# Weight loads of the dilated-attention phase merged into two-step DMAs, with their own completion semaphores

A Trainium2 kernel in raw Bass, reviewed for correctness before it was run.

## The reference

~~~python
import jax, jax.numpy as jnp
from jax import lax
import numpy as np
D_MODEL = 2048
BATCH = 1
SEQ = 256
DEPTH = 2
N_A_LAYERS = DEPTH // 2
N_B_LAYERS = DEPTH - N_A_LAYERS
MLA_HEADS = 16
Q_LORA = 512
KV_LORA = 512
QK_NOPE = 128
QK_ROPE = 64
QK_HEAD = QK_NOPE + QK_ROPE
V_HEAD = 128
MLA_WIDTH = MLA_HEADS * V_HEAD
A_IN_COLS = Q_LORA + KV_LORA + QK_ROPE + MLA_WIDTH
ROPE_THETA = 10000.0
Q_BLOCK = 128
DIL_GROUPS = ((128, 1), (512, 4), (2048, 16))
N_GROUPS = 3
DIL_HEADS = 16
DIL_HEAD_DIM = 128
DIL_WIDTH = DIL_HEADS * DIL_HEAD_DIM
B_Q_COLS = N_GROUPS * DIL_WIDTH
B_IN_COLS = B_Q_COLS + DIL_WIDTH
KV_SHARED_COLS = 2 * N_GROUPS * DIL_WIDTH
LOOKBACK = 128
BAND_BLK = 128
ALIBI_MAX = 8.0
EPS = 1e-6
NEG_INF = -1e30
kernel_name = "yoco_mla_dilated_alibi_hybrid"
def rms_norm(x, g):
    xf = x.astype(jnp.float32)
    y = xf * lax.rsqrt(jnp.mean(xf * xf, axis=-1, keepdims=True) + EPS)
    return y.astype(x.dtype) * g
def rope(x, pos):
    half = QK_ROPE // 2
    inv = ROPE_THETA ** (-jnp.arange(half, dtype=jnp.float32) / half)
    ang = pos.astype(jnp.float32)[:, None] * inv[None, :]
    cos = jnp.cos(ang)[None, :, None, :]
    sin = jnp.sin(ang)[None, :, None, :]
    x1 = x[..., :half].astype(jnp.float32)
    x2 = x[..., half:].astype(jnp.float32)
    out = jnp.concatenate([x1 * cos - x2 * sin, x2 * cos + x1 * sin], axis=-1)
    return out.astype(x.dtype)
def causal_dense_attention(q, k, v):
    B, S, H, E = q.shape
    nb = S // Q_BLOCK
    scale = E ** -0.5
    kpos = jnp.arange(S)
    def one_block(i):
        start = i * Q_BLOCK
        qb = lax.dynamic_slice_in_dim(q, start, Q_BLOCK, axis=1)
        s = jnp.einsum('bqhe,bkhe->bhqk', qb, k, preferred_element_type=jnp.float32) * scale
        qpos = start + jnp.arange(Q_BLOCK)
        s = jnp.where(kpos[None, :] <= qpos[:, None], s, NEG_INF)
        p = jax.nn.softmax(s, axis=-1)
        return jnp.einsum('bhqk,bkhd->bqhd', p.astype(v.dtype), v)
    o = lax.map(one_block, jnp.arange(nb))
    return jnp.moveaxis(o, 0, 1).reshape(B, S, H, v.shape[-1]).astype(q.dtype)
def dilated_group_attention(q, k, v, dilation, slopes):
    B, S, H, E = q.shape
    L = S // dilation
    nb = -(-L // BAND_BLK)
    Lp = nb * BAND_BLK
    def strided(a, front):
        a = a.reshape(B, L, dilation, H, E).transpose(0, 2, 1, 3, 4)
        return jnp.pad(a, ((0, 0), (0, 0), (front, Lp - L), (0, 0), (0, 0)))
    qs = strided(q, 0).reshape(B, dilation, nb, BAND_BLK, H, E)
    kp = strided(k, BAND_BLK)
    vp = strided(v, BAND_BLK)
    def band(a):
        prev = a[:, :, :Lp].reshape(B, dilation, nb, BAND_BLK, H, E)
        cur = a[:, :, BAND_BLK:].reshape(B, dilation, nb, BAND_BLK, H, E)
        return jnp.concatenate([prev, cur], axis=3)
    kb, vb = band(kp), band(vp)
    s = jnp.einsum('brnqhe,brnkhe->brnhqk', qs, kb, preferred_element_type=jnp.float32)
    rel = jnp.arange(BAND_BLK)[:, None] + BAND_BLK - jnp.arange(2 * BAND_BLK)[None, :]
    key_n = (jnp.arange(nb)[:, None] - 1) * BAND_BLK + jnp.arange(2 * BAND_BLK)[None, :]
    valid = ((rel >= 0) & (rel <= LOOKBACK))[None] & (key_n >= 0)[:, None, :]
    alibi = -slopes[:, None, None] * (dilation * rel).astype(jnp.float32)[None]
    s = jnp.where(valid[None, None, :, None], s * (E ** -0.5) + alibi[None, None, None], NEG_INF)
    m = jnp.max(s, axis=-1, keepdims=True)
    p = jnp.exp(s - m)
    den = jnp.sum(p, axis=-1)
    o = jnp.einsum('brnhqk,brnkhe->brnqhe', p.astype(v.dtype), vb, preferred_element_type=jnp.float32)
    o = o / jnp.moveaxis(den, 3, 4)[..., None]
    lse = jnp.moveaxis(m[..., 0] + jnp.log(den), 3, 4)
    def unstrided(a):
        a = a.reshape((B, dilation, Lp) + a.shape[4:])[:, :, :L]
        return jnp.swapaxes(a, 1, 2).reshape((B, S) + a.shape[3:])
    return unstrided(o), unstrided(lse)
def mla_layer(h, ln, w_in, ln_q, w_q_up, ln_kv, w_kv_up, g_q, g_k, w_o):
    B, S, _ = h.shape
    u = rms_norm(h, ln) @ w_in
    c_q = u[..., :Q_LORA]
    c_kv = u[..., Q_LORA:Q_LORA + KV_LORA]
    k_pe = u[..., Q_LORA + KV_LORA:Q_LORA + KV_LORA + QK_ROPE]
    gate = u[..., Q_LORA + KV_LORA + QK_ROPE:]
    q = (rms_norm(c_q, ln_q) @ w_q_up).reshape(B, S, MLA_HEADS, QK_HEAD)
    kv = (rms_norm(c_kv, ln_kv) @ w_kv_up).reshape(B, S, MLA_HEADS, QK_NOPE + V_HEAD)
    v = kv[..., QK_NOPE:]
    k = jnp.concatenate([kv[..., :QK_NOPE],
                         jnp.broadcast_to(k_pe[:, :, None, :], (B, S, MLA_HEADS, QK_ROPE))], axis=-1)
    q = rms_norm(q, g_q)
    k = rms_norm(k, g_k)
    pos = jnp.arange(S)
    q = jnp.concatenate([q[..., :QK_NOPE], rope(q[..., QK_NOPE:], pos)], axis=-1)
    k = jnp.concatenate([k[..., :QK_NOPE], rope(k[..., QK_NOPE:], pos)], axis=-1)
    o = causal_dense_attention(q, k, v).reshape(B, S, MLA_WIDTH)
    return h + (o * jax.nn.silu(gate)) @ w_o
def shared_kv(h, ln, w_kv, g_k):
    B, S, _ = h.shape
    u = (rms_norm(h, ln) @ w_kv).reshape(B, S, 2, N_GROUPS, DIL_HEADS, DIL_HEAD_DIM)
    k = rms_norm(u[:, :, 0], g_k[:, None, :])
    v = u[:, :, 1]
    return k, v
def dilated_layer(h, k_sh, v_sh, ln, w_in, g_q, w_o):
    B, S, _ = h.shape
    u = rms_norm(h, ln) @ w_in
    q_all = u[..., :B_Q_COLS].reshape(B, S, N_GROUPS, DIL_HEADS, DIL_HEAD_DIM)
    gate = u[..., B_Q_COLS:]
    slopes = 2.0 ** (-ALIBI_MAX * jnp.arange(1, DIL_HEADS + 1, dtype=jnp.float32) / DIL_HEADS)
    outs, lses = [], []
    for g, (_, dil) in enumerate(DIL_GROUPS):
        q = rms_norm(q_all[:, :, g], g_q[g])
        o_g, lse_g = dilated_group_attention(q, k_sh[:, :, g], v_sh[:, :, g], dil, slopes)
        outs.append(o_g)
        lses.append(lse_g)
    wts = jax.nn.softmax(jnp.stack(lses, axis=-1), axis=-1)
    o = jnp.einsum('bshge,bshg->bshe', jnp.stack(outs, axis=3), wts)
    o = o.astype(h.dtype).reshape(B, S, DIL_WIDTH)
    return h + (o * jax.nn.silu(gate)) @ w_o
def setup_inputs(seed: int = 0) -> dict:
    key = jax.random.key(seed)
    ks = jax.random.split(key, 20)
    f32 = jnp.float32
    def w(k, shape, fan_in):
        return jax.random.normal(k, shape, f32) * (fan_in ** -0.5)
    def gain(k, shape):
        return 1.0 + 0.02 * jax.random.normal(k, shape, f32)
    nA, nB = N_A_LAYERS, N_B_LAYERS
    return {
        "x": jax.random.normal(ks[0], (BATCH, SEQ, D_MODEL), f32),
        "a_ln": gain(ks[1], (nA, D_MODEL)),
        "a_w_in": w(ks[2], (nA, D_MODEL, A_IN_COLS), D_MODEL),
        "a_ln_q": gain(ks[3], (nA, Q_LORA)),
        "a_w_q_up": w(ks[4], (nA, Q_LORA, MLA_HEADS * QK_HEAD), Q_LORA),
        "a_ln_kv": gain(ks[5], (nA, KV_LORA)),
        "a_w_kv_up": w(ks[6], (nA, KV_LORA, MLA_HEADS * (QK_NOPE + V_HEAD)), KV_LORA),
        "a_q_norm": gain(ks[7], (nA, QK_HEAD)),
        "a_k_norm": gain(ks[8], (nA, QK_HEAD)),
        "a_w_o": w(ks[9], (nA, MLA_WIDTH, D_MODEL), MLA_WIDTH),
        "kv_ln": gain(ks[10], (D_MODEL,)),
        "kv_w": w(ks[11], (D_MODEL, KV_SHARED_COLS), D_MODEL),
        "kv_k_norm": gain(ks[12], (N_GROUPS, DIL_HEAD_DIM)),
        "b_ln": gain(ks[13], (nB, D_MODEL)),
        "b_w_in": w(ks[14], (nB, D_MODEL, B_IN_COLS), D_MODEL),
        "b_q_norm": gain(ks[15], (nB, N_GROUPS, DIL_HEAD_DIM)),
        "b_w_o": w(ks[16], (nB, DIL_WIDTH, D_MODEL), DIL_WIDTH),
    }
def reference(x, a_ln, a_w_in, a_ln_q, a_w_q_up, a_ln_kv, a_w_kv_up, a_q_norm, a_k_norm, a_w_o,
              kv_ln, kv_w, kv_k_norm, b_ln, b_w_in, b_q_norm, b_w_o):
    h = x
    k_sh, v_sh = None, None
    for layer in range(DEPTH):
        if layer < N_A_LAYERS:
            i = layer
            h = mla_layer(h, a_ln[i], a_w_in[i], a_ln_q[i], a_w_q_up[i], a_ln_kv[i], a_w_kv_up[i],
                          a_q_norm[i], a_k_norm[i], a_w_o[i])
        else:
            if layer == N_A_LAYERS:
                k_sh, v_sh = shared_kv(h, kv_ln, kv_w, kv_k_norm)
            j = layer - N_A_LAYERS
            h = dilated_layer(h, k_sh, v_sh, b_ln[j], b_w_in[j], b_q_norm[j], b_w_o[j])
    return h
_drawn_inputs = setup_inputs
def setup_inputs(seed=0):
    import zlib
    import numpy as np
    out = dict(_drawn_inputs(seed))
    spreads = {}
    factors = {'a_ln': 8.0,
     'a_ln_q': 8.0,
     'a_ln_kv': 8.0,
     'a_q_norm': 8.0,
     'a_k_norm': 8.0,
     'kv_ln': 8.0,
     'kv_k_norm': 8.0,
     'b_ln': 8.0,
     'b_q_norm': 8.0}
    for name, (base, spread) in spreads.items():
        noise = np.random.default_rng([zlib.crc32(name.encode()), seed]).standard_normal(out[name].shape)
        drawn = base * np.exp(spread * noise) if base else spread * noise
        out[name] = __import__('jax').numpy.asarray(drawn.astype(out[name].dtype))
    for name, factor in factors.items():
        out[name] = (out[name] * factor).astype(out[name].dtype)
    return out
~~~

## The kernel before

This version passed the check below.

Parts that the change does not touch are left out, as marked.

~~~python
from contextlib import ExitStack
import numpy as np
import concourse.bass as bass
from concourse import mybir
F32 = mybir.dt.float32
F32R = mybir.dt.float32r
ALU = mybir.AluOpType
ACT = mybir.ActivationFunctionType
AX_X = mybir.AxisListType.X
P = 128
SEQ = 256
D = 2048
KC = D // P
TILES = SEQ // P
HEADS = 16
PAIRS = HEADS // 2
LORA = 512
LC = LORA // P
ROPE = 64
HALF = ROPE // 2
QK = P + ROPE
GROUPS = 3
EPS = 1e-6
NEG = -1e30
RING = 4
WARM = 3
LOW_0 = 13
STEP = 2 * 512
SET_UPS = 3 + 2
MLA_STEPS = 8
Q_STEP = 2 * 384
B_STEPS = 40
OUT_STEPS = 32
IN_STEPS = 2 * 8 + 1
MLA_0 = IN_STEPS
OUT_A_0 = MLA_0 + MLA_STEPS * PAIRS
B_0 = OUT_A_0 + OUT_STEPS
OUT_B_0 = B_0 + B_STEPS * PAIRS
LAST = OUT_B_0 + OUT_STEPS
B_QUARTERS = B_STEPS // 2
# ... lines 41 to 44 left out
OUT_FILLS = 4
OUT_ORDER = [(j, q) for j in (0, 1) for q in range(7)] + [(0, 7), (1, 7)] + [(j, q) for j in (2, 3) for q in range(8)]
OUT_FILL_END = [max(k for k, (j, _) in enumerate(OUT_ORDER) if j == fill) for fill in range(OUT_FILLS)]
Q01, K01, K2V0, V12, Q2GATE = range(5)
B_CHAINS = [(Q01, 3, 4), (K01, 7, 4), (K2V0, 11, 2), (Q2GATE, 19, 2)]
MLA_CHAIN_0 = 2
B_CHAIN_0 = MLA_CHAIN_0 + 2 * PAIRS
UNITS = 4
# ... lines 53 to 58 left out
def mla_prob_round(i, u):
    return mla_round(i, (1 if isinstance(i, int) and i == PAIRS else 2) + u)
def mla_units(i, s, later):
    return [(i - back, back % 2, stage, s + 8 * (back - 1) - 3 - stage)
# ... lines 63 to 68 left out
B_LAST_SLOTS = [0, 1, 3, 5, 7, 9, 10, 11, 12]
def token_order():
    return np.arange(SEQ).reshape(P, TILES).T.reshape(-1)
GAIN_COLS = {}
# ... lines 73 to 77 left out
N_GAINS = _at
CONST_COLS = {}
# ... lines 80 to 85 left out
N_MLA_CONSTS = CONST_COLS["sin"][1]
N_PHASE = 2 * TILES * 512
assert _at <= N_PHASE
def build_program(nc, xT, x_tok, identity, consts, alibis, gains, w_in, w_pe, w_kv, w_gate, w_q, w_out_a, w_b, w_out_b, outT):
    ctx = ExitStack()
    with ctx:
        def sb(name, shape, dt=F32):
            return ctx.enter_context(nc.sbuf_tensor(name, shape, dt))
        def sem(name):
            return ctx.enter_context(nc.semaphore(name))
        def split_pair(name, shape):
            return sb(name + "_hi", shape, F32R), sb(name + "_lo", shape, F32R)
        raw = sb("raw", [P, RING, STEP])
        w = split_pair("w", [P, RING, STEP])
        res = sb("res", [P, KC, SEQ])
        xa = split_pair("xa", [P, KC, SEQ])
# ... lines 102 to 134 left out
        den_inv = sb("den_inv", [P, UNITS])
        acc = ctx.enter_context(nc.psum_tensor("acc", [P, 2, TILES, 512], F32))
        score = ctx.enter_context(nc.psum_tensor("score", [P, 512], F32))
        turn = ctx.enter_context(nc.psum_tensor("turn", [P, 512], F32))
        pv_bank = ctx.enter_context(nc.psum_tensor("pv_bank", [P, 512], F32))
        og_bank = ctx.enter_context(nc.psum_tensor("og_bank", [P, 512], F32))
        pv = pv_bank[:, 0:P]
        ogT = og_bank[:, 0:P]
        x_sum = [bank[:, P:P + 1] for bank in (pv_bank, og_bank)]
        def cst(name):
            a, b = CONST_COLS[name]
            return phase[:, a:b]
        def gn(name):
            a, b = GAIN_COLS[name]
            return gain[:, a:b]
        causal = cst("causal")
        alibi = phase[:].rearrange("p (h t k) -> p h t k", h=2, t=TILES)
        cos = cst("cos").rearrange("p (t d) -> p t d", t=TILES)
        sin = cst("sin").rearrange("p (t d) -> p t d", t=TILES)
        ropes = cst("ropes").rearrange("p (w m k) -> p w m k", w=2, m=4)
        rot, rot_a, rot_b = (cst(n).rearrange("p (t u d) -> p t u d", t=TILES, u=2)
                             for n in ("rot", "rot_a", "rot_b"))
        k_pe = cst("k_pe").rearrange("p (t d) -> p t d", t=TILES)
        def even_odd(x):
            return x.rearrange("p c (m t) -> p c t m", t=TILES)
        def squares_of(j):
            return rows[:, j % 2].rearrange("p t (a k) -> p (t a) k", a=2)
        tok_parts = [rows[:, 0].rearrange("p t k -> p (t k)"), rows[:, 1].rearrange("p t k -> p (t k)"),
                     kT[:, 0:D // 2], qT[:, 0:D // 2]]
        def reduced(j):
            return prob[:, j // 2, (j % 2) * SEQ:(j % 2 + 1) * SEQ]
        pe_T = og[0:ROPE].rearrange("p a k -> p (a k)")
        x_loaded = [sem(f"x_loaded{j}") for j in range(4)]
        x_first = sem("x_first")
        x_first_ready = sem("x_first_ready")
        first_full = sem("first_full")
        first_hi = sem("first_hi")
        first_lo = sem("first_lo")
        warm_set = sem("warm_set")
        tok_loaded = [sem(f"tok_loaded{m}") for m in range(2 * TILES)]
        tok_squares = sem("tok_squares")
        tok_sums = sem("tok_sums")
        gains_loaded = sem("gains_loaded")
        loaded = sem("loaded")
        raw_full = [sem(f"raw_full{s}") for s in range(RING)]
        hi_ready = sem("hi_ready")
        lo_ready = [sem("lo_dve"), sem("lo_pool")]
        lat_hi = sem("lat_hi")
        x_hi = sem("x_hi")
        o_hi = sem("o_hi")
        slot_used = sem("slot_used")
        set_up = sem("set_up")
        x_ready = sem("x_ready")
        xb_ready = sem("xb_ready")
        x_squares = sem("x_squares")
        x_reduced = sem("x_reduced")
        x_sums = sem("x_sums")
        x_mean = sem("x_mean")
        x_scaled = sem("x_scaled")
        r_ready = sem("r_ready")
        r_half_ready = sem("r_half_ready")
        h_half = sem("h_half")
        h_ready = sem("h_ready")
        squares = sem("squares")
        sums = sem("sums")
        means = sem("means")
        rms_ready = sem("rms_ready")
        rows_ready = sem("rows_ready")
        turn_full = sem("turn_full")
        turn_read = sem("turn_read")
        rot_step = sem("rot_step")
        pe_T_ready = sem("pe_T_ready")
        pe_turned = sem("pe_turned")
        pe_ready = sem("pe_ready")
        pe_sums = sem("pe_sums")
        pe_rotated = sem("pe_rotated")
        pe_squares = sem("pe_squares")
        v_act = sem("v_act")
        v_dve = sem("v_dve")
        tables = sem("tables")
        gate_tanh = sem("gate_tanh")
        gate_step = sem("gate_step")
        gate_done = sem("gate_done")
        scored = sem("scored")
        mask_done = sem("mask_done")
        top_ready = sem("top_ready")
        prob_ready = sem("prob_ready")
        den_ready = sem("den_ready")
        pv_ready = sem("pv_ready")
        og_ready = sem("og_ready")
        og_turned = sem("og_turned")
        o_ready = sem("o_ready")
        mask_begun = sem("mask_begun")
        store_begun = sem("store_begun")
        alibi_ready = sem("alibi_ready")
        stored = sem("stored")
        def latent_bank(c, k):
            return og_bank if (c, k) == (1, 1) else turn
        def step_count(n, static_n):
            return n if isinstance(n, int) else n[0] * n[1] + static_n
        def low_of(n, static_n):
            if static_n < LOW_0:
                return lo_ready[static_n % 2], static_n // 2 + 1
            return lo_ready[0], step_count(n, static_n) - (LOW_0 // 2 - 1)
        block = ctx.enter_context(nc.Block())
        @block.sync
        def _(sp):
            sp.dma_start(gain[:], gains).then_inc(gains_loaded, 16)
            def load_x(j):
                sp.dma_start(res[:, 4 * j:4 * j + 4], xT[:, 4 * j:4 * j + 4]).then_inc(x_loaded[j], 16)
            def load(n, static_n, src, width):
                s = static_n % RING
                if static_n >= RING:
                    signal, count = low_of(n - RING if isinstance(n, int) else n, static_n - RING)
                    sp.wait_ge(signal, count)
                sp.dma_start(raw[:, s, 0:width], src).then_inc(raw_full[s], 16)
            sp.dma_start(res[:, 0:2], xT[:, 0:2]).then_inc(x_first, 16)
            sp.dma_start(raw[:, 0, 0:STEP // 2], w_in[0, :, 0:STEP // 2]).then_inc(first_full, 16)
            sp.dma_start(raw[:, 0, STEP // 2:STEP], w_in[0, :, STEP // 2:STEP]).then_inc(raw_full[0], 16)
            sp.dma_start(res[:, 2:4], xT[:, 2:4]).then_inc(x_loaded[0], 16)
            for n in range(2 * 8):
                if n:
                    load(n, n, w_in[n], STEP)
                if 4 <= n < 4 + 2 * TILES:
                    sp.dma_start(tok_parts[n - 4], x_tok[n - 4]).then_inc(tok_loaded[n - 4], 16)
                if n in (1, 2, 3):
                    load_x(n)
                if n == 3:
                    sp.dma_start(ident[:], identity).then_inc(loaded, 16)
                    sp.dma_start(phase[:, 0:N_MLA_CONSTS], consts).then_inc(loaded, 16)
            load(16, 16, w_pe, KC * ROPE)
            with sp.Fori(0, PAIRS) as i:
                for k in range(2):
                    load((i, MLA_STEPS), MLA_0 + k, w_kv[i, k], STEP)
                for k in range(4):
                    load((i, MLA_STEPS), MLA_0 + 2 + k, w_gate[i, k], STEP)
                for k in range(2):
                    load((i, MLA_STEPS), MLA_0 + 6 + k, w_q[i, k], Q_STEP)
            with sp.Fori(0, OUT_STEPS // 8) as j:
                for q in range(8):
                    load((j, 8), OUT_A_0 + q, w_out_a[j, q], STEP)
            with sp.Fori(0, PAIRS) as i:
                for s in range(B_STEPS):
                    load((i, B_STEPS), B_0 + s, w_b[i, s], STEP)
            with sp.Fori(0, OUT_STEPS // 8) as j:
                for q in range(8):
                    load((j, 8), OUT_B_0 + q, w_out_b[j, q], STEP)
            for j in range(OUT_FILLS):
                sp.wait_ge(h_half, OUT_FILLS + j + 1)
                sp.dma_start(outT[:, 4 * j:4 * j + 2], res[:, 4 * j:4 * j + 2]).then_inc(stored, 16)
                sp.wait_ge(h_ready, OUT_FILLS + j + 1)
                sp.dma_start(outT[:, 4 * j + 2:4 * j + 4], res[:, 4 * j + 2:4 * j + 4]).then_inc(stored, 16)
            sp.wait_ge(stored, 32 * OUT_FILLS)
        @block.gpsimd
        def _(pool):
            nc.gpsimd.memset(mhalf[:], -0.5).then_inc(set_up, 1)
            nc.gpsimd.memset(ones[:], 1.0).then_inc(set_up, 1)
            nc.gpsimd.memset(half[:], 0.5).then_inc(set_up, 1)
            for q_rope in q_ropes:
                nc.gpsimd.memset(q_rope, 0.0).then_inc(set_up, 1)
            pool.wait_ge(set_up, SET_UPS)
            def lows(n, static_n, width=STEP):
                s = static_n % RING
                pool.wait_ge(hi_ready, step_count(n, static_n) + 1)
                nc.gpsimd.tensor_tensor(w[1][:, s, 0:width], raw[:, s, 0:width], w[0][:, s, 0:width].bitcast(F32),
                                        ALU.subtract).then_inc(lo_ready[1], 1)
            def stream_rms(g):
                pool.wait_ge(x_mean, g + 1)
                nc.gpsimd.tensor_tensor(r[:], x_ms[:], mhalf[:, 0:TILES], ALU.pow).then_inc(r_ready, 1)
            def chain(c, width):
                pool.wait_ge(means, c + 1)
                nc.gpsimd.tensor_tensor(rms[:, 0:width], ms[:, 0:width], mhalf[:, 0:width], ALU.pow)\
                    .then_inc(rms_ready, 1)
            lows(1, 1)
            lows(3, 3)
            for n in range(IN_STEPS):
                if n == 7:
                    stream_rms(0)
                    chain(0, TILES)
                if n == 15:
                    chain(1, TILES)
                if n + 4 < LOW_0 and n % 2:
                    lows(n + 4, n + 4)
            with pool.Fori(0, PAIRS) as i:
                for s in range(MLA_STEPS):
                    if s == 1:
                        chain(i * 2 + MLA_CHAIN_0, 2 * TILES)
                    if s == 7:
                        chain(i * 2 + (MLA_CHAIN_0 + 1), 2 * TILES)
            pool.wait_ge(loaded, 48)
            pool.sem_inc(alibi_ready, 1)
            def b_pair(i, attend):
                for s in range(B_QUARTERS):
                    if not attend and s == 2:
                        stream_rms(1)
                    for k, (_, at, units) in enumerate(B_CHAINS):
                        if s == at:
                            chain(i * 4 + (B_CHAIN_0 + k), units * TILES)
                    if attend and s == 13:
                        halve(i - 1)
            def halve(i):
                pool.wait_ge(mask_done, i * UNITS + (B_UNIT_0 + UNITS))
                nc.gpsimd.tensor_tensor(phase[:], phase[:], half[:].broadcast_to([P, N_PHASE]), ALU.mult)\
                    .then_inc(alibi_ready, 1)
            b_pair(0, False)
            with pool.Fori(1, PAIRS) as i:
                b_pair(i, True)
        @block.scalar
        def _(act):
            def highs(n, static_n, width=STEP, count=2):
                for k in range(count):
                    m = n + k if isinstance(n, int) else n
                    sn = static_n + k
                    s = sn % RING
                    if sn >= RING:
                        act.wait_ge(slot_used, step_count(m, sn) - (RING - 1))
                    if isinstance(m, int):
                        act.wait_ge(raw_full[s], 16 * (m // RING + 1))
                    else:
                        act.wait_ge(raw_full[s], m[0] * (16 * m[1] // RING) + 16 * (sn // RING + 1))
                    nc.scalar.activation(w[0][:, s, 0:width], raw[:, s, 0:width], ACT.Copy).then_inc(hi_ready, 1)
            def token_squares(m):
                act.wait_ge(tok_loaded[m], 16)
                nc.scalar.activation(tok_parts[m], tok_parts[m], ACT.Square, accum_out=tok_ss[:, m:m + 1])\
                    .then_inc(tok_squares, 1)
            def stream_squares(j):
                if j >= 2:
                    act.wait_ge(x_reduced, j - 1)
                nc.scalar.activation(squares_of(j), res[:, 4 * j:4 * j + 4], ACT.Square).then_inc(x_squares, 1)
            def half_r(g):
                act.wait_ge(r_ready, g + 1)
                nc.scalar.activation(r_half[:], r[:], ACT.Copy, scale=0.5).then_inc(r_half_ready, 1)
            def chain_squares(c, buf, steps, pair, width):
                act.wait_ge(slot_used, steps)
                nc.scalar.activation(rows[:, buf, :, 0:width], acc[:, pair, :, 0:width], ACT.Square)\
                    .then_inc(squares, 1)
            def turned(rnd, dst, width, g=None):
                act.wait_ge(turn_full, rnd + 1)
                if g is None:
                    last = nc.scalar.activation(dst, turn[:, 0:width], ACT.Copy)
                else:
                    last = nc.scalar.activation(dst, turn[:, 0:width], ACT.Copy, scale=g)
                last.then_inc(turn_read, 1)
            def latent_highs(c, k):
                ln = gn("ln_kv" if c == 0 else "ln_q")
                act.wait_ge(turn_full, 2 * c + k + 1)
                for m in range(2):
                    last = nc.scalar.activation(lat[0][:, c, 2 * k + m], latent_bank(c, k)[:, m * SEQ:(m + 1) * SEQ],
                                                ACT.Copy, scale=ln[:, 2 * k + m:2 * k + m + 1])
                last.then_inc(lat_hi, 1)
            def unit_exp(U, u, width):
                act.wait_ge(top_ready, U + 1)
                nc.scalar.activation(prob[:, u % 2, 0:width], prob[:, u % 2, 0:width], ACT.Exp,
                                     bias=top_neg[:, u:u + 1], accum_out=den[:, u:u + 1])\
                    .then_inc(prob_ready, 1)
            def unit_turned(rnd, u, width):
                turned(rnd, probT[:, 0:width], width)
            def unit_store(U, i, u):
                act.wait_ge(og_turned, U + 1)
                act.sem_inc(store_begun, 1)
                nc.scalar.activation(oT[0][:, bass.ds(i * 2 + u // 2, 1), (u % 2) * P:(u % 2 + 1) * P].rearrange(
                    "p a k -> p (a k)"), ogT, ACT.Copy).then_inc(o_hi, 1)
            act.wait_ge(first_full, 16)
            nc.scalar.activation(w[0][:, 0, 0:STEP // 2], raw[:, 0, 0:STEP // 2], ACT.Copy).then_inc(first_hi, 1)
            act.wait_ge(raw_full[0], 16)
            nc.scalar.activation(w[0][:, 0, STEP // 2:STEP], raw[:, 0, STEP // 2:STEP], ACT.Copy).then_inc(hi_ready, 1)
            highs(1, 1, count=3)
            act.wait_ge(gains_loaded, 16)
            for n in range(IN_STEPS):
                if 3 <= n < 3 + 2 * TILES:
# ... lines 405 to 412 left out
                if n == 16:
                    act.wait_ge(slot_used, IN_STEPS)
                    nc.scalar.activation(pe_T, acc[0:ROPE, 0, 0, 0:SEQ], ACT.Copy).then_inc(pe_T_ready, 1)
                highs(n + 4, n + 4, KC * ROPE if n + 4 == 16 else STEP, count=1)
            latent_highs(1, 0)
            latent_highs(1, 1)
            act.wait_ge(pe_turned, 1)
            for t in range(TILES):
                last = nc.scalar.activation(k_pe[:, t], score[:, t * ROPE:(t + 1) * ROPE], ACT.Copy,
# ... lines 422 to 427 left out
            def gate_tanhs(steps, par, pair, col=0):
                act.wait_ge(slot_used, steps)
                for t in range(TILES):
                    last = nc.scalar.activation(gate[:, par, t], acc[:, pair, t, col:col + 2 * P], ACT.Tanh,
# ... lines 432 to 438 left out
            def mla_keys_turned(par, rnd):
                base = par * 768
                act.wait_ge(turn_full, rnd + 1)
                nc.scalar.activation(kT[:, base:base + 512], turn[:], ACT.Copy, scale=gn("k_nope"))
                nc.scalar.activation(kT[:, base + 512:base + 768], og_bank[:, P:P + SEQ], ACT.Copy)\
                    .then_inc(turn_read, 1)
            def mla_queries_turned(par, rnd):
                act.wait_ge(turn_full, rnd + 1)
                nc.scalar.activation(qT[:, par * 512:(par + 1) * 512], turn[:], ACT.Copy, scale=gn("q_nope"))
                for h in range(2):
# ... lines 449 to 460 left out
            def mla_pair(i, par, later):
                for s in range(MLA_STEPS):
                    if s == 1:
                        mla_keys(i, par)
                    if s == 7:
                        chain_squares(i * 2 + (MLA_CHAIN_0 + 1), (MLA_CHAIN_0 + 1) % 2, i * MLA_STEPS + (MLA_0 + 8),
                                      (par + MLA_FILL_0 + 2) % 2, 384)
                    if s == 2 and later:
                        mla_queries_turned(1 - par, mla_round(i, 0))
                    if s == 3:
                        mla_keys_turned(par, mla_round(i, 1) if later else 4)
                    mla_attend(i, s, later)
                    if s == 5:
                        gate_tanhs(i * MLA_STEPS + (MLA_0 + 6), par, (par + MLA_FILL_0 + 1) % 2)
                    highs((i, MLA_STEPS), MLA_0 + 4 + s, Q_STEP if s in (2, 3) else STEP, count=1)
            mla_pair(0, 0, 0)
            mla_pair(1, 1, 1)
            with act.Fori(0, (PAIRS - 2) // 2) as t:
                mla_pair(t * 2 + 2, 0, 2)
                mla_pair(t * 2 + 3, 1, 2)
            for k in range(OUT_STEPS):
# ... lines 482 to 484 left out
                if k == 10:
                    act.wait_ge(mask_done, UNITS * PAIRS)
                    act.dma_start(phase[:], alibis).then_inc(loaded, 16)
                if k in (16, 17, 24):
                    j = (16, 17, 24).index(k)
                    act.wait_ge(h_ready, j + 1)
                    stream_squares(j)
                highs(OUT_A_0 + 4 + k, OUT_A_0 + 4 + k, count=1)
            def b_fill(i, par, f):
                return i * B_STEPS + (B_0 + 8 * (f + 1)), (B_FILL_0 + par + f) % 2
            def b_attend(i, s):
                if s == 1:
                    turned(b_round(i, 0), qT[:, 1024:1536], 512, q_gain[:, 2:3])
                for stage, u in b_units(s):
                    U = (i - 1) * UNITS + (B_UNIT_0 + u)
# ... lines 500 to 505 left out
            def b_pair(i, par, attend):
                for s in range(B_QUARTERS):
                    highs((i, B_STEPS), B_0 + 4 + 2 * s, count=1)
                    if not attend and s == 0:
                        act.wait_ge(h_ready, OUT_FILLS)
                        stream_squares(3)
                    if not attend and s == 3:
                        half_r(1)
                    if attend:
# ... lines 515 to 536 left out
                    if s == 15:
                        n, pair = b_fill(i, par, V12)
                        act.wait_ge(slot_used, n)
                        nc.scalar.activation(v[:, 256:768], acc[:, pair, 0], ACT.Copy, scale=r[:, 0:1])\
                            .then_inc(v_act, 1)
                    if s == 19:
                        n, pair = b_fill(i, par, Q2GATE)
                        chain_squares(i * 4 + (B_CHAIN_0 + 3), 1, n, pair, 256)
                        gate_tanhs(n, 0, pair, 2 * P)
                    highs((i, B_STEPS), B_0 + 5 + 2 * s, count=1)
            q_gain = gn("q_group")
            b_pair(0, 0, False)
            b_pair(1, 1, True)
            with act.Fori(0, (PAIRS - 2) // 2) as t:
                b_pair(t * 2 + 2, 0, True)
                b_pair(t * 2 + 3, 1, True)
            for k in range(OUT_STEPS):
                if k in B_LAST_SLOTS:
                    b_attend(PAIRS, B_LAST_SLOTS.index(k))
                if k < OUT_STEPS - 4:
                    highs(OUT_B_0 + 4 + k, OUT_B_0 + 4 + k, count=1)
        @block.vector
        def _(dve):
            def lows(n, static_n, width=STEP):
                if static_n < LOW_0 and static_n % 2:
                    return
                s = static_n % RING
                dve.wait_ge(hi_ready, step_count(n, static_n) + 1)
                nc.vector.tensor_tensor(w[1][:, s, 0:width], raw[:, s, 0:width], w[0][:, s, 0:width].bitcast(F32),
                                        ALU.subtract).then_inc(lo_ready[0], 1)
            def scaled_stream(dst, ln, j, k, view=lambda x: x, first=0, chunks=4):
                at = slice(4 * j + first, 4 * j + first + chunks)
                src = view(res[:, at])
                hi, lo = (d[:, at] if src.shape[2] == SEQ else d[:, at].rearrange("p c (t m) -> p c t m", t=TILES)
                          for d in dst)
                g = gn(ln)[:, at]
                g_all = g.rearrange("p (c k) -> p c k", k=1) if src.shape[2] == SEQ \
                    else g.rearrange("p (c k m) -> p c k m", k=1, m=1)
                nc.vector.tensor_tensor(hi, src, g_all.broadcast_to(src.shape), ALU.mult).then_inc(x_hi, 1)
                dve.wait_ge(x_hi, k + 1)
# ... lines 577 to 581 left out
            def latent_lows(c, k):
                ln = gn("ln_kv" if c == 0 else "ln_q")
                dve.wait_ge(lat_hi, 2 * c + k + 1)
                for m in range(2):
# ... lines 586 to 639 left out
            def unit_mask(U, u, bias, width, iteration=None):
                dve.wait_ge(scored, U + 1)
                if iteration is not None and u == 0:
                    dve.wait_ge(alibi_ready, iteration + 1)
                dve.sem_inc(mask_begun, 1)
# ... lines 645 to 674 left out
            dve.wait_ge(first_hi, 1)
            nc.vector.tensor_tensor(w[1][:, 0, 0:STEP // 2], raw[:, 0, 0:STEP // 2],
                                    w[0][:, 0, 0:STEP // 2].bitcast(F32), ALU.subtract).then_inc(first_lo, 1)
            dve.wait_ge(hi_ready, 1)
            nc.vector.tensor_tensor(w[1][:, 0, STEP // 2:STEP], raw[:, 0, STEP // 2:STEP],
                                    w[0][:, 0, STEP // 2:STEP].bitcast(F32), ALU.subtract).then_inc(lo_ready[0], 1)
            dve.wait_ge(x_loaded[0], 16)
            scaled_stream(xa, "a_ln", 0, 1, first=2, chunks=2).then_inc(x_ready, 1)
# ... lines 683 to 721 left out
            for n in range(8, IN_STEPS):
# ... lines 723 to 726 left out
                if n == 16:
                    latent_rows(1)
                lows(n + 4, n + 4, KC * ROPE if n + 4 == 16 else STEP)
            latent_lows(1, 0)
            latent_lows(1, 1)
# ... lines 732 to 797 left out
            def mla_pair(i, par, later):
                for s in range(MLA_STEPS):
                    if s == 2:
                        mla_key_rows(i, par)
                    mla_attend(i, par, s, later)
                    if s == 0 and later:
                        mla_query_rows(i - 1, 1 - par)
                        mla_query_rotate(i - 1)
# ... lines 806 to 809 left out
                    if s == 7:
                        mla_query_sums(i)
                    lows((i, MLA_STEPS), MLA_0 + 4 + s, Q_STEP if s in (2, 3) else STEP)
            mla_pair(0, 0, 0)
            mla_pair(1, 1, 1)
# ... lines 815 to 817 left out
            def add_stream(j, step_0, fill_0, h_0):
                dve.wait_ge(slot_used, step_0 + OUT_FILL_END[j] + 1)
                for a in range(2):
                    at = res[:, 4 * j + 2 * a:4 * j + 2 * a + 2]
                    add = acc[:, (fill_0 + j) % 2, a]
                    if h_0:
                        at, add = even_odd(at), add.rearrange("p (b t m) -> p b t m", b=2, t=TILES)
                    else:
                        add = add.rearrange("p (b k) -> p b k", b=2)
                    nc.vector.tensor_tensor(at, add, at, ALU.add).then_inc((h_half, h_ready)[a], 1)
# ... lines 828 to 843 left out
            def b_attend(i, s, par_before):
                if s == 0:
                    b_rows(i - 1, par_before, 3)
                for stage, u in b_units(s):
                    U = (i - 1) * UNITS + (B_UNIT_0 + u)
# ... lines 849 to 864 left out
            def b_pair(i, par, attend):
                for s in range(B_QUARTERS):
                    lows((i, B_STEPS), B_0 + 4 + 2 * s)
                    if not attend and s == 0:
                        scaled_stream(xa, "kv_ln", OUT_FILLS - 1, 12, even_odd).then_inc(x_ready, 1)
                        stream_reduce(OUT_FILLS - 1)
                    if not attend and s == 2:
                        stream_mean()
                    if attend:
# ... lines 874 to 879 left out
                    if s == 15:
                        dve.wait_ge(slot_used, i * B_STEPS + (B_0 + 32))
                        nc.vector.tensor_scalar(v[:, 768 + 256:2 * 768], acc[:, (B_FILL_0 + par + V12) % 2, 1], r[:, 1:2],
                                                None, ALU.mult).then_inc(v_dve, 1)
                    if s == 19:
                        gates(i + PAIRS, gate[:, 0], (B_FILL_0 + par + Q2GATE) % 2, 2 * P)
                    lows((i, B_STEPS), B_0 + 5 + 2 * s)
            b_pair(0, 0, False)
            b_pair(1, 1, True)
# ... lines 889 to 891 left out
            for k in range(OUT_STEPS):
                if k in B_LAST_SLOTS:
                    b_attend(PAIRS, B_LAST_SLOTS.index(k), 1)
                if k in OUT_FILL_END:
                    add_stream(OUT_FILL_END.index(k), OUT_B_0, OUT_B_FILL_0, OUT_FILLS)
                if k < OUT_STEPS - 4:
                    lows(OUT_B_0 + 4 + k, OUT_B_0 + 4 + k)
        @block.tensor
        def _(pe):
            def use_step(n, static_n):
                signal, count = low_of(n, static_n)
                pe.wait_ge(signal, count)
                return static_n % RING
            def three(out, x, y, start, stop, **more):
                for k, (a, b) in enumerate(((0, 0), (0, 1), (1, 0))):
                    last = nc.tensor.matmul(out, x(a), y(b), start=start and k == 0, stop=stop and k == 2, **more)
                return last
            def project(n, static_n, count, pair, x, chunk_0, chunks, width, start, stop):
                for m in range(count):
                    slot = use_step(n + m if isinstance(n, int) else n, static_n + m) if static_n else 0
                    for k in range(chunks):
                        if static_n == 0:
                            pe.wait_ge(*((first_lo, 1), (lo_ready[0], 1))[k])
                        first, final = m == 0 and k == 0, m == count - 1 and k == chunks - 1
                        for t in range(TILES):
                            last = three(acc[:, pair, t, 0:width],
                                         lambda a: x[a][:, chunk_0 + m * chunks + k, t * P:(t + 1) * P],
                                         lambda b: w[b][:, slot, k * width:(k + 1) * width],
                                         start and first, stop and final)
                    last.then_inc(slot_used, 1)
            def stream_sums():
# ... lines 923 to 928 left out
            def turn_rows(rnd, blocks):
                if not isinstance(rnd, int) or rnd:
                    pe.wait_ge(turn_read, rnd)
                for src, col in blocks:
# ... lines 933 to 951 left out
            def latent_turn(c, k):
                if k == 0:
                    pe.wait_ge(rows_ready, c + 1)
                if latent_bank(c, k) is turn and 2 * c + k:
                    pe.wait_ge(turn_read, 2 * c + k)
                for m in range(2):
# ... lines 958 to 965 left out
            for n in range(IN_STEPS - 1):
                c, m = n // 8, n % 8
                if n == 0:
                    pe.wait_ge(x_first_ready, 1)
                elif c == 0:
                    pe.wait_ge(x_ready, m // 2 + 1)
                project(n, n, 1, c, xa, 2 * m, 2, LORA, m == 0, m == 7)
# ... lines 973 to 976 left out
            n = IN_STEPS - 1
            slot = use_step(n, n)
            pe.wait_ge(rows_ready, 1)
            for c in range(KC):
                last = three(acc[0:ROPE, 0, 0, 0:SEQ], lambda a: w[a][:, slot, c * ROPE:(c + 1) * ROPE],
                             lambda b: xa[b][:, c], c == 0, c == KC - 1)
            last.then_inc(slot_used, 1)
# ... lines 984 to 1016 left out
            def mla_attend(i, par, s, later):
                for pair, back, stage, u in mla_units(i, s, later):
                    rnd = mla_prob_round(i if back else i - 1, u)
                    U = pair * UNITS + u
                    if stage == 3:
# ... lines 1022 to 1032 left out
            def mla_pair(i, par, later):
                n = (i, MLA_STEPS)
                fill = par + MLA_FILL_0
                for s in range(MLA_STEPS):
                    if s == 0:
                        if later:
                            pe.wait_ge(gate_step, i)
                        else:
                            pe.wait_ge(rows_ready, 2)
                    if s == 2:
# ... lines 1043 to 1047 left out
                    if s < 2:
                        project(n, MLA_0 + s, 1, fill % 2, latents[0], 2 * s, 2, 512, s == 0, s == 1)
                    elif s < 6:
                        project(n, MLA_0 + s, 1, (fill + 1) % 2, xa, 4 * (s - 2), 4, 256, s == 2, s == 5)
                    else:
                        project(n, MLA_0 + s, 1, fill % 2, latents[1], 2 * (s - 6), 2, 384, s == 6, s == 7)
                    if s == 2 and later:
                        mla_queries_turned(i, par, mla_round(i, 0))
                    mla_attend(i, par, s, later)
                    if s == 3:
                        mla_turn(i * 2 + MLA_CHAIN_0, MLA_CHAIN_0 % 2, mla_round(i, 1) if later else 4, og_bank)
            latents = [tuple(x[:, c] for x in lat) for c in range(2)]
            mla_pair(0, 0, 0)
# ... lines 1061 to 1064 left out
            def out_projection(step_0, fill_0, before, h_0, units, attend):
                for at, (j, q) in enumerate(OUT_ORDER):
                    n = fill_0 + j
                    if q == 0:
                        if j >= 2:
                            pe.wait_ge(h_ready, h_0 + j - 1)
                        else:
                            for signal, value in before[j]:
                                pe.wait_ge(signal, value)
                    m = step_0 + at
                    s = use_step(m, m)
# ... lines 1076 to 1091 left out
            B_X = {Q01: xb, K01: xa, K2V0: xa, V12: xa, Q2GATE: xb}
# ... lines 1093 to 1111 left out
            def b_attend(i, s):
                if s == 1:
                    b_turn(i - 1, 3, b_round(i, 0), 0)
                for stage, u in b_units(s):
                    U = (i - 1) * UNITS + (B_UNIT_0 + u)
# ... lines 1117 to 1198 left out
def kernel(**inputs):
# ... lines 1200 to 1243 left out
    args = [nc.dram_tensor(k, x.shape, mybir.dt.from_np(x.dtype), kind="ExternalInput").ap()
            for k, x in arrays.items()]
    args.append(nc.dram_tensor("out_T", (P, KC, SEQ), F32, kind="ExternalOutput").ap())
# ... lines 1247 to 1250 left out
~~~

## The change

The dilated layer streams 40 weight steps per head pair through a four-slot ring, one DMA per step. The change loads steps 1 to 38 of each pair as 19 two-slot DMAs and keeps steps 0 and 39 single, because the phase starts at ring slot 1 and a two-slot load must not wrap. Larger transfers spread the fixed DMA cost over more bytes. Four new semaphores count the new loads, `raw_of` maps a step to its semaphore and count, and the later output projection subtracts the 320 steps that no longer raise `raw_full`.

~~~diff
--- before.py
+++ after.py
@@ -176,8 +176,11 @@
         tok_sums = sem("tok_sums")
         gains_loaded = sem("gains_loaded")
         loaded = sem("loaded")
         raw_full = [sem(f"raw_full{s}") for s in range(RING)]
+        raw_first_full = sem("raw_first_full")
+        raw_last_full = sem("raw_last_full")
+        raw_two_full = [sem(f"raw_two_full{s}") for s in range(2)]
         hi_ready = sem("hi_ready")
         lo_ready = [sem("lo_dve"), sem("lo_pool")]
         lat_hi = sem("lat_hi")
         x_hi = sem("x_hi")
@@ -231,8 +234,16 @@
         def latent_bank(c, k):
             return og_bank if (c, k) == (1, 1) else turn
         def step_count(n, static_n):
             return n if isinstance(n, int) else n[0] * n[1] + static_n
+        def raw_of(n, static_n):
+            i, s = (n[0], static_n - B_0) if not isinstance(n, int) else divmod(n - B_0, B_STEPS)
+            if s == 0:
+                return raw_first_full, i + 1
+            if s == B_STEPS - 1:
+                return raw_last_full, i + 1
+            two = (s - 1) // 2
+            return raw_two_full[two % 2], i * (B_STEPS // 4 - two % 2) + (two // 2 + 1)
         def low_of(n, static_n):
             if static_n < LOW_0:
                 return lo_ready[static_n % 2], static_n // 2 + 1
             return lo_ready[0], step_count(n, static_n) - (LOW_0 // 2 - 1)
@@ -273,10 +284,16 @@
             with sp.Fori(0, OUT_STEPS // 8) as j:
                 for q in range(8):
                     load((j, 8), OUT_A_0 + q, w_out_a[j, q], STEP)
             with sp.Fori(0, PAIRS) as i:
-                for s in range(B_STEPS):
-                    load((i, B_STEPS), B_0 + s, w_b[i, s], STEP)
+                for s in [0, *range(1, B_STEPS - 1, 2), B_STEPS - 1]:
+                    slot, count = (B_0 + s) % RING, 1 if s in (0, B_STEPS - 1) else 2
+                    signal, value = low_of((i, B_STEPS), B_0 + s + count - 1 - RING)
+                    sp.wait_ge(signal, value)
+                    full = raw_first_full if s == 0 else raw_last_full if s == B_STEPS - 1 else \
+                        raw_two_full[(s - 1) // 2 % 2]
+                    sp.dma_start(raw[:, slot:slot + count], w_b[i, s:s + count].rearrange("s p k -> p s k"))\
+                        .then_inc(full, 16)
             with sp.Fori(0, OUT_STEPS // 8) as j:
                 for q in range(8):
                     load((j, 8), OUT_B_0 + q, w_out_b[j, q], STEP)
             for j in range(OUT_FILLS):
@@ -347,10 +364,13 @@
                     sn = static_n + k
                     s = sn % RING
                     if sn >= RING:
                         act.wait_ge(slot_used, step_count(m, sn) - (RING - 1))
-                    if isinstance(m, int):
-                        act.wait_ge(raw_full[s], 16 * (m // RING + 1))
+                    if B_0 <= sn < OUT_B_0 and (not isinstance(m, int) or m < OUT_B_0):
+                        signal, value = raw_of(m, sn)
+                        act.wait_ge(signal, value * 16)
+                    elif isinstance(m, int):
+                        act.wait_ge(raw_full[s], 16 * ((m if m < B_0 else m - (OUT_B_0 - B_0)) // RING + 1))
                     else:
                         act.wait_ge(raw_full[s], m[0] * (16 * m[1] // RING) + 16 * (sn // RING + 1))
                     nc.scalar.activation(w[0][:, s, 0:width], raw[:, s, 0:width], ACT.Copy).then_inc(hi_ready, 1)
             def token_squares(m):
~~~

## The check

The check is the build for the chip, then a run in the instruction-level simulator with its race detector on. The run must end, and the outputs must be finite and agree with the reference within bounds. The ways it can end:

A. it passes
B. a data race: two accesses to the same memory (SBUF, PSUM or DRAM) that nothing orders, a PSUM bank conflict among them
C. a semaphore race: a wait that different increments can meet, or an increment or clear that is not ordered with a wait and can change what the wait sees
D. deadlock or hang: instructions wait on each other for ever, whether the build finds the cycle, the simulator stops, or the run times out
E. NaN or inf turns up in an output or on the way
F. wrong values: finite, but they differ from the reference by more than the check allows
G. a read of memory that was never written or still holds another tile's data, or an access out of bounds
H. the build refuses the kernel: no space, an operand or instruction that the hardware rules do not allow, or a check of the builder such as low-precision accumulation
I. the chip stops the program with an error

## The review, before the run

The constants are `MLA_0` = 17, `OUT_A_0` = 81, `B_0` = 113, `OUT_B_0` = 433 and `RING` = 4.

**Slots.** `B_0` % 4 is 1, so step 0 takes slot 1. Steps (1,2) take slots 2–3, (3,4) take 0–1, and so on to (37,38) in 2–3; step 39 takes slot 0. No pair wraps. Safe.

**Reuse of raw.** A load waits for `low_of((i, B_STEPS), B_0 + s + count - 1 - RING)`, the low of the later old occupant. The vector engine issues lows in order, and each low follows its high, so both slots are free. Safe.

**New wait edge.** A pair starting at s now needs low s-3 instead of s-4. That low is the vector engine's next ring step and needs nothing from a later high. This adds no cycle.

**Semaphore sharing.** `raw_two_full[0]` serves slots 2–3 and `raw_two_full[1]` slots 0–1. The next DMA on either starts only after the previous data was awaited, raised and lowered, so two DMAs never share a semaphore in flight. Safe.

**Counts for s in 0..39.** There are 19 pairs per trip, 10 on `raw_two_full[0]` and 9 on `[1]`. The expression `i * (B_STEPS // 4 - two % 2) + (two // 2 + 1)` matches them.

**Entry to the phase.** `highs(OUT_A_0 + 4 + k, ...)` with k = 28..31 passes ints 113..116. `divmod` gives s = 0..3, which is correct.

**Output projection ints.** Before the phase slot 1 has 28 increments and slot 0 has 29. An int m of 433 would give (433-320)//4+1 = 29, and 436 would give 30. The offset is right.

**Shapes.** `w_b[i, s:s + count].rearrange("s p k -> p s k")` matches `raw[:, slot:slot + count]`. Arithmetic and dtypes are unchanged.

**Tuple steps beyond 39: the least trusted place.** The scalar engine runs four steps ahead. `b_pair` calls `highs((i, B_STEPS), B_0 + 4 + 2 * s, count=1)` and `B_0 + 5 + 2 * s` for s up to 19, so the static step runs from `B_0+4` to `B_0+43`. The old formula was linear in the step and crossed into the next pair correctly.

`raw_of` takes `(n[0], static_n - B_0)` for a tuple and does not wrap at `B_STEPS`. Its s can therefore be 40..43, which should mean steps 0..3 of pair i+1. The guard `B_0 <= sn < OUT_B_0` admits them, since 153..156 are below 433.

For pair 0 and s = 40, neither special case matches. `two` = 19, so the result is `raw_two_full[1]` with count 0*9 + 10, a wait for 160. The correct answer is `raw_first_full` with count 2, a wait for 32.

Pair 0 raises `raw_two_full[1]` nine times, to 144. The tenth increment is pair 1's load of steps (3,4), global steps 156–157.
- That load waits for `low_of((1, 40), B_0 + 3 + 2 - 1 - 4)`: `lo_ready[0]` >= 153-5 = 148, the low of step 153.
- The low of step 153 waits for `hi_ready` >= 154, the high of step 153.
- The high of step 153 is the scalar instruction standing behind the wait for 160.

The cycle is closed: scalar waits for the DMA, sync for the vector engine, and the vector engine for scalar. The tensor engine then stops for want of the low of step 153. This happens in quarter 18 of the first pair, before any output is stored.

The last pair has the same defect: its s = 40..43 are output-projection steps that raise `raw_full`, yet it would wait on the pair semaphores.

Up to the stall all reads follow a full wait, so no race, unwritten read or wrong value should be reported earlier. The build has no scheduler that would see this cycle; the simulator should stop with every engine waiting.

Chances: A 3%, B 1%, C 2%, D 90%, E 0%, F 1%, G 1%, H 2%, I 0%.

Forecast: D.

## The result

The version deadlocked.

~~~text
DeadlockException: Deadlock detected!
simulate(): machine quiescent with 46 timeline(s) still parked — deadlock:
  core 0 I-10224: parked on SemWait { wait: SyncWait { sync_type: semaphore, id: 127, ant_name: Some("lo_dve"), wait_mode: sem_ge_reg, wait_value: None, wait_reg: Some("SP_tmp_264") }, receive_overhead_ns: 0 }
  core 0 I-1376: parked on SemWait { wait: SyncWait { sync_type: semaphore, id: 125, ant_name: Some("raw_two_full1"), wait_mode: sem_ge_imm, wait_value: Some(160), wait_reg: None }, receive_overhead_ns: 8 }
  core 0 I-1378: parked on DeviceAcquire { device: Engine { engine: Activation, component: WAIT_STAGE }, role: OTHER, parts: DeviceParts { mask: 65535, mode: 0 } }
  core 0 I-3446: parked on SemWait { wait: SyncWait { sync_type: semaphore, id: 126, ant_name: Some("hi_ready"), wait_mode: sem_ge_imm, wait_value: Some(154), wait_reg: None }, receive_overhead_ns: 7 }
  core 0 I-3448: parked on DeviceAcquire { device: Engine { engine: DVE, component: WAIT_STAGE }, role: OTHER, parts: DeviceParts { mask: 65535, mode: 0 } }
  core 0 I-3450: parked on DeviceAcquire { device: Engine { engine: DVE, component: WAIT_STAGE }, role: OTHER, parts: DeviceParts { mask: 65535, mode: 0 } }
  core 0 I-3452: parked on DeviceAcquire { device: Engine { engine: DVE, component: WAIT_STAGE }, role: OTHER, parts: DeviceParts { mask: 65535, mode: 0 } }
  core 0 I-3454: parked on DeviceAcquire { device: Engine { engine: DVE, component: WAIT_STAGE }, role: OTHER, parts: DeviceParts { mask: 65535, mode: 0 } }
  core 0 I-562: parked on SemWait { wait: SyncWait { sync_type: semaphore, id: 147, ant_name: Some("means"), wait_mode: sem_ge_imm, wait_value: Some(22), wait_reg: None }, receive_overhead_ns: 35 }
  core 0 I-564: parked on DeviceAcquire { device: Engine { engine: Pool, component: WAIT_STAGE }, role: OTHER, parts: DeviceParts { mask: 65535, mode: 0 } }
  core 0 I-7101: parked on DeviceAcquire { device: Engine { engine: PE, component: WAIT_STAGE }, role: OTHER, parts: DeviceParts { mask: 65535, mode: 0 } }
  core 0 I-7101: parked on SemWait { wait: SyncWait { sync_type: semaphore, id: 127, ant_name: Some("lo_dve"), wait_mode: sem_ge_imm, wait_value: Some(148), wait_reg: None }, receive_overhead_ns: 29 }
  core 0 I-7102: parked on DeviceAcquire { device: Engine { engine: PE, component: WAIT_STAGE }, role: OTHER, parts: DeviceParts { mask: 65535, mode: 0 } }
  core 0 I-7103: parked on DeviceAcquire { device: Engine { engine: PE, component: WAIT_STAGE }, role: OTHER, parts: DeviceParts { mask: 65535, mode: 0 } }
[cut]
~~~

## The repair

A later version passed the same check. Against the failing version:

~~~diff
--- before.py
+++ after.py
@@ -171,19 +171,19 @@
         first_hi = sem("first_hi")
         first_lo = sem("first_lo")
         warm_set = sem("warm_set")
         tok_loaded = [sem(f"tok_loaded{m}") for m in range(2 * TILES)]
         tok_squares = sem("tok_squares")
         tok_sums = sem("tok_sums")
         gains_loaded = sem("gains_loaded")
         loaded = sem("loaded")
         raw_full = [sem(f"raw_full{s}") for s in range(RING)]
-        raw_first_full = sem("raw_first_full")
+        raw_fifth_full = sem("raw_fifth_full")
         raw_last_full = sem("raw_last_full")
         raw_two_full = [sem(f"raw_two_full{s}") for s in range(2)]
         hi_ready = sem("hi_ready")
         lo_ready = [sem("lo_dve"), sem("lo_pool")]
         lat_hi = sem("lat_hi")
         x_hi = sem("x_hi")
         o_hi = sem("o_hi")
         slot_used = sem("slot_used")
         set_up = sem("set_up")
@@ -230,25 +230,37 @@
         mask_begun = sem("mask_begun")
         store_begun = sem("store_begun")
         alibi_ready = sem("alibi_ready")
         stored = sem("stored")
         def latent_bank(c, k):
             return og_bank if (c, k) == (1, 1) else turn
         def step_count(n, static_n):
             return n if isinstance(n, int) else n[0] * n[1] + static_n
         def raw_of(n, static_n):
-            i, s = (n[0], static_n - B_0) if not isinstance(n, int) else divmod(n - B_0, B_STEPS)
-            if s == 0:
-                return raw_first_full, i + 1
+            slot = static_n % RING
+            if static_n < B_0:
+                if isinstance(n, int):
+                    return raw_full[slot], n // RING + 1
+                return raw_full[slot], n[0] * (n[1] // RING) + (static_n // RING + 1)
+            earlier = (B_0 - 1 - slot) // RING + 1
+            if isinstance(n, int) and n >= OUT_B_0:
+                return raw_full[slot], earlier + PAIRS + (n - OUT_B_0) // RING + 1
+            i, s = divmod(n - B_0, B_STEPS) if isinstance(n, int) else (n[0], static_n - B_0)
+            if s >= B_STEPS:
+                return raw_full[slot], i + (earlier + 2)
+            if s < RING:
+                return raw_full[slot], i + (earlier + 1)
+            if s == RING:
+                return raw_fifth_full, i + 1
             if s == B_STEPS - 1:
                 return raw_last_full, i + 1
-            two = (s - 1) // 2
-            return raw_two_full[two % 2], i * (B_STEPS // 4 - two % 2) + (two // 2 + 1)
+            two = (s - RING - 1) // 2
+            return raw_two_full[two % 2], i * (9 - two % 2) + (two // 2 + 1)
         def low_of(n, static_n):
             if static_n < LOW_0:
                 return lo_ready[static_n % 2], static_n // 2 + 1
             return lo_ready[0], step_count(n, static_n) - (LOW_0 // 2 - 1)
         block = ctx.enter_context(nc.Block())
         @block.sync
         def _(sp):
             sp.dma_start(gain[:], gains).then_inc(gains_loaded, 16)
             def load_x(j):
@@ -279,24 +291,23 @@
                     load((i, MLA_STEPS), MLA_0 + k, w_kv[i, k], STEP)
                 for k in range(4):
                     load((i, MLA_STEPS), MLA_0 + 2 + k, w_gate[i, k], STEP)
                 for k in range(2):
                     load((i, MLA_STEPS), MLA_0 + 6 + k, w_q[i, k], Q_STEP)
             with sp.Fori(0, OUT_STEPS // 8) as j:
                 for q in range(8):
                     load((j, 8), OUT_A_0 + q, w_out_a[j, q], STEP)
             with sp.Fori(0, PAIRS) as i:
-                for s in [0, *range(1, B_STEPS - 1, 2), B_STEPS - 1]:
-                    slot, count = (B_0 + s) % RING, 1 if s in (0, B_STEPS - 1) else 2
+                for s in [*range(RING + 1), *range(RING + 1, B_STEPS - 1, 2), B_STEPS - 1]:
+                    slot, count = (B_0 + s) % RING, 2 if RING < s < B_STEPS - 1 else 1
                     signal, value = low_of((i, B_STEPS), B_0 + s + count - 1 - RING)
                     sp.wait_ge(signal, value)
-                    full = raw_first_full if s == 0 else raw_last_full if s == B_STEPS - 1 else \
-                        raw_two_full[(s - 1) // 2 % 2]
+                    full, _ = raw_of((i, B_STEPS), B_0 + s)
                     sp.dma_start(raw[:, slot:slot + count], w_b[i, s:s + count].rearrange("s p k -> p s k"))\
                         .then_inc(full, 16)
             with sp.Fori(0, OUT_STEPS // 8) as j:
                 for q in range(8):
                     load((j, 8), OUT_B_0 + q, w_out_b[j, q], STEP)
             for j in range(OUT_FILLS):
                 sp.wait_ge(h_half, OUT_FILLS + j + 1)
                 sp.dma_start(outT[:, 4 * j:4 * j + 2], res[:, 4 * j:4 * j + 2]).then_inc(stored, 16)
                 sp.wait_ge(h_ready, OUT_FILLS + j + 1)
@@ -359,25 +370,20 @@
         @block.scalar
         def _(act):
             def highs(n, static_n, width=STEP, count=2):
                 for k in range(count):
                     m = n + k if isinstance(n, int) else n
                     sn = static_n + k
                     s = sn % RING
                     if sn >= RING:
                         act.wait_ge(slot_used, step_count(m, sn) - (RING - 1))
-                    if B_0 <= sn < OUT_B_0 and (not isinstance(m, int) or m < OUT_B_0):
-                        signal, value = raw_of(m, sn)
-                        act.wait_ge(signal, value * 16)
-                    elif isinstance(m, int):
-                        act.wait_ge(raw_full[s], 16 * ((m if m < B_0 else m - (OUT_B_0 - B_0)) // RING + 1))
-                    else:
-                        act.wait_ge(raw_full[s], m[0] * (16 * m[1] // RING) + 16 * (sn // RING + 1))
+                    signal, value = raw_of(m, sn)
+                    act.wait_ge(signal, value * 16)
                     nc.scalar.activation(w[0][:, s, 0:width], raw[:, s, 0:width], ACT.Copy).then_inc(hi_ready, 1)
             def token_squares(m):
                 act.wait_ge(tok_loaded[m], 16)
                 nc.scalar.activation(tok_parts[m], tok_parts[m], ACT.Square, accum_out=tok_ss[:, m:m + 1])\
                     .then_inc(tok_squares, 1)
             def stream_squares(j):
                 if j >= 2:
                     act.wait_ge(x_reduced, j - 1)
                 nc.scalar.activation(squares_of(j), res[:, 4 * j:4 * j + 4], ACT.Square).then_inc(x_squares, 1)
~~~

## Which parts matter

Each of these was run through the same check:

- only the part of the repair at lines 288 to 293 (from `for s in [0, *range(1, B_STEPS - 1, 2), B_STEPS - 1]:`) of the failing version: failed with a semaphore race ("SemaphoreRace: Activation (I-1250) waits for semaphore $124 raw_two_full0 >= 16, which can be met by SP (I-263) (incremented it to 16) and also by SP (I-271) (incremented it to 32): on hardware the wait may pass after either.")
- only the part of the repair at lines 368 to 374 (from `if B_0 <= sn < OUT_B_0 and (not isinstance(m, int) or m < OUT_B_0):`) of the failing version: was refused by the build ("ValueError: I-603: sem-ge-imm wait on semaphore #125 (raw_two_full1) compares with -400, which the hardware reads as unsigned 4294966896. A wait value must be between 0 and 2147483647. /   line 1263, in kernel: got = run_bass_kernel_spmd(nc, [arrays], core_ids=[0]).results[0]["out_T"]")
- the repair without its part at lines 368 to 374 (from `if B_0 <= sn < OUT_B_0 and (not isinstance(m, int) or m < OUT_B_0):`) of the failing version: failed with a data race ("RaceCondition: Single-core race (core 0) / READ(raw) without proper synchronization with prior op WRITE(raw) that updates raw_full1 to 608, but this READ only waited on raw_full1 >= 592. The prior op is SDMA packets on HWDGE queue of SP (qSPDynamicHW) engines 0,1,2,3,4,5,6,7,8,9,10,11,12,13,14,15 (#314 on engine 0). / Prior Instruction I-480 :  SP DMACopy out=[dt.float32@raw_set+1024:[[4096, 128], [1, 1024]], R64[SP_bcreg0_lo:SP_bcreg0_hi]] in=[dt.float32@in_w_out_b_set:R[SP_tmp_478][[1024, 128], [1, 1024]], R64[SP_bcreg0_lo:SP_bcreg0_hi]] queue=qSPDynam")

## Why

**The lines at fault.** The scalar engine runs four ring steps ahead. In `b_pair` it calls `highs((i, B_STEPS), B_0 + 4 + 2 * s, count=1)` and the same with `B_0 + 5`, for s up to 19. The static step therefore reaches `B_0 + 43`.

The new helper takes `(n[0], static_n - B_0)` for a tuple and never carries 40..43 into the next pair. The old count, `m[0] * (16 * m[1] // RING) + 16 * (sn // RING + 1)`, was linear in the step and crossed the boundary correctly.

**The arithmetic.** In quarter 18 of pair 0 the scalar engine reaches global step 153, which is step 0 of pair 1. `raw_of` sees s = 40, so `two` is 19. It returns `raw_two_full[1]` with count 0·9 + 10, a wait for 160. The load that fills step 153 raises `raw_first_full` instead.

Pair 0 raises `raw_two_full[1]` nine times, to 144. The tenth increment belongs to pair 1's load of steps 3 and 4.

**The cycle, each engine in its own code order.**
- Vector has done the lows through step 152, so `lo_dve` is 147. It stands at the low of step 153, parked on `hi_ready` at 154.
- Sync has passed pair 1's waits for 144 (step 0) and 146 (steps 1 and 2). Next is the load of steps 3 and 4, which needs 148. The tool shows it parked on `lo_dve` by register; the value 148 comes from this count.
- Scalar stands at the high of step 153, parked on `raw_two_full1` at 160.

Scalar waits for sync's load, sync for vector's low, and vector for scalar's high. The tensor engine is parked on `lo_dve` at 148, the low of step 153. The data of step 153 had already been requested; only the wait named the wrong semaphore.

By the same formula steps 41 and 42 get the right semaphore and count while another pair follows, but step 43 does not. In the last pair all four would wait for counts never reached: for s = 40, 73 increments where only 72 exist. That was not run.

**The repair.** Steps 0 to 3 of each pair are loaded singly and raise `raw_full[slot]`, as the output projection does. The branch `if s >= B_STEPS:` returns `raw_full[slot], i + (earlier + 2)`. For the last pair in slot 1 this is 7 + 28 + 2 = 37, equal to the integer branch at step 433. One traced loop body therefore waits correctly whether a pair or the projection follows. This is a cure: each wait names the load that fills its slot.

Step 4 goes to `raw_fifth_full`, so that steps 5 to 38 form 17 unwrapped two-slot loads.

**What the runs of parts decide.** Neither part that was run alone suffices.
- The sync part alone gives the semaphore race. The old `raw_of` puts the now single loads of steps 1 and 2 on `raw_two_full[0]`, both waited for at 16.
- The scalar part alone is refused. For step 1 the old `raw_of` computes −25·16 = −400.
- The repair without the scalar part races. For step 437 the old projection count asks for 480, but `raw_full1` must reach 608 because the pairs now add eight increments. The 592 is the last pair's correct wait for step 433.

The part in `raw_of` was not run alone. Only wrapping s into pair i+1 would leave the last pair waiting on pair semaphores; not run.

Putting step 4 on a separate semaphore is a design choice whose necessity the evidence does not settle.

## On a chip

On a chip the scalar engine would also wait for an increment that cannot come, so the kernel would hang until the execution timeout. This rests on the counts in the code and on the Trainium skill, "Debugging Trainium Hangs", which lists unsatisfiable semaphore waits as a usual cause of kernel hangs; no chip run is shown.

## The review in hindsight

The forecast was right, and the tool's numbers match those in the review: 160 on `raw_two_full1`, 154 on `hi_ready` and, for the tensor engine, 148 on `lo_dve`.

The deciding step was to take the largest static step the caller passes, `B_0+43`, and push s = 40 through `raw_of`, after finding that its counts held for s in 0..39. The review then named the load that brings the tenth increment and followed its wait back to the scalar engine. That turned a wrong count into a closed cycle, and it is why the letter was a deadlock and not a data race.

The review worked only s = 40 of the four overhanging steps. That was enough for the first failure, and it also saw that the last pair's overhang belongs to the output projection.

## What to carry to other kernels

When a linear wait count is replaced by a per-step table, evaluate the table at every index its callers pass, including the prefetch steps that run past the end of a trip. Do this for the last trip too: each wait in a traced loop body names one semaphore, so where the last trip's prefetch passes through the same wait, let the steps after the loop raise the same semaphore, with counts that continue. If the new wait is too high, find which load brings the missing increment and what that load itself waits for. Change the loads, the count function and every waiter together; the runs of parts here failed with a semaphore race, a build refusal and a data race.
